# A change to a kernel

A Trainium2 kernel in Tile for eight cores. Each change is traced through the code before it is run; then its result is given, and at the end why.

## The inputs

From the reference program:

~~~python
D_MODEL = 1024
BATCH = 1
SEQ = 1024
DEPTH = 1
DEC_BATCH = 1
DEC_SEQ = 512
PAST_LEN = 128
A_HEADS = 8
A_HEAD_DIM = 128
A_WIDTH = A_HEADS * A_HEAD_DIM
B_WIDTH = D_MODEL
CONV_WIDTH = 3
CHUNK = 64
EPS = 1e-6
F_MIN = 1e-20
SPLIT_WIDTHS = (A_WIDTH, A_WIDTH, A_WIDTH, A_WIDTH, A_WIDTH, B_WIDTH, B_WIDTH, B_WIDTH, B_WIDTH, D_MODEL, D_MODEL)
PROJ_WIDTH = sum(SPLIT_WIDTHS)
SPLIT_POINTS = tuple(sum(SPLIT_WIDTHS[:j + 1]) for j in range(len(SPLIT_WIDTHS) - 1))
kernel_name = "hgrn2_shortconv_gated_hybrid_encoder"
_drawn_inputs = setup_float32
def setup_float32(seed: int = 0) -> dict:
    key = jax.random.key(0)
    ks = jax.random.split(key, 14)
    f32 = jnp.float32
    nrm = jax.random.normal
    return {
        "x_prompt": nrm(ks[0], (BATCH, SEQ, D_MODEL), f32),
        "x_sample": nrm(ks[1], (DEC_BATCH, DEC_SEQ, D_MODEL), f32),
        "norm_g": 1.0 + 0.05 * nrm(ks[2], (DEPTH, D_MODEL), f32),
        "w_in": nrm(ks[3], (DEPTH, D_MODEL, PROJ_WIDTH), f32) * (D_MODEL ** -0.5),
        "lb_fwd": 1.0 + 0.1 * nrm(ks[4], (DEPTH, A_WIDTH), f32),
        "lb_bwd": 1.0 + 0.1 * nrm(ks[5], (DEPTH, A_WIDTH), f32),
        "hnorm_g": 1.0 + 0.05 * nrm(ks[6], (DEPTH, A_WIDTH), f32),
        "conv_w": nrm(ks[7], (DEPTH, CONV_WIDTH, B_WIDTH), f32) * (CONV_WIDTH ** -0.5),
        "conv_b": 0.02 * nrm(ks[8], (DEPTH, B_WIDTH), f32),
        "w_a": nrm(ks[9], (DEPTH, A_WIDTH, D_MODEL), f32) * (A_WIDTH ** -0.5),
        "w_b": nrm(ks[10], (DEPTH, B_WIDTH, D_MODEL), f32) * (B_WIDTH ** -0.5),
        "w_o": nrm(ks[11], (DEPTH, D_MODEL, D_MODEL), f32) * (D_MODEL ** -0.5),
        "final_g": 1.0 + 0.05 * nrm(ks[12], (D_MODEL,), f32),
    }
def setup_float32(seed=0):
    import zlib
    import numpy as np
    out = dict(_drawn_inputs(seed))
    spreads = {}
    factors = {'hnorm_g': 3.718, 'conv_b': 8.0}
    for name, (base, spread) in spreads.items():
        noise = np.random.default_rng([zlib.crc32(name.encode()), seed]).standard_normal(out[name].shape)
        drawn = base * np.exp(spread * noise) if base else spread * noise
        out[name] = __import__('jax').numpy.asarray(drawn.astype(out[name].dtype))
    for name, factor in factors.items():
        out[name] = (out[name] * factor).astype(out[name].dtype)
    return out
def setup_inputs():
    return {k: jnp.asarray(v).astype(jnp.bfloat16) for k, v in setup_float32(0).items()}
~~~

## The kernel

This version passes the check below.

~~~python
from contextlib import ExitStack
import numpy as np
import concourse.bass as bass
from concourse import mybir
from concourse.libnrt import (PhysicalAddress, get_dma_mask_from_physical, logical_to_physical_core_id)
BF = mybir.dt.bfloat16
F32 = mybir.dt.float32
U8 = mybir.dt.uint8
ACT = mybir.ActivationFunctionType
ALU = mybir.AluOpType
ENG = mybir.EngineType
D = 1024
KT = 8
NWARM = 13
HI = 300
EPS = 1e-6
F_MIN = 1e-20
LEVELS = (1, 2, 4, 8, 16, 32, 64)
ALL = [list(range(8))]
S_Q, S_FF, S_FB, S_I, S_ZA, S_CB, S_CC, S_CX, S_ZB = range(9)
def input_shard_spec():
    return {"x_sample": (None, ("core_a", "core_b", "hbm"), None)}
def _ap(t, off, dims):
    a = t[:]
    return bass.AP(a.tensor, a.offset + off, [list(a.ap[0])] + [list(d) for d in dims])
def kernel(tc, ins, outs):
    nc = tc.nc
    masks_np = np.zeros((128, 5, 128), np.uint8)
    s_i = np.arange(128)[:, None]
    t_i = np.arange(128)[None, :]
    for li, b in enumerate(LEVELS[:5]):
        masks_np[:, li, :] = ((s_i // b) ^ 1) == (t_i // b)
    masks_d = nc.inline_tensor(masks_np, name="lvl_masks")
    quad_d = nc.inline_tensor(((s_i % 32) == (t_i % 32)).astype(np.float32), name="quad_c")
    groups = [(0, 0), (0, 512), (1, 0)]
    xin = (ins["x_prompt"], ins["x_sample"])
    with ExitStack() as es:
        cp = es.enter_context(tc.sbuf_pool(name="const", bufs=1))
        wp = es.enter_context(tc.sbuf_pool(name="work", bufs=2))
        pp = es.enter_context(tc.psum_pool(name="ps", bufs=2))
        es.enter_context(tc.manual_schedule(engines={ENG.PE, ENG.Pool, ENG.SP}))
        def scr(name):
            return wp.tile([128, 512], BF, name=name, tag="scr", bufs=7)
        def sc_tile(shape):
            return pp.tile(shape, F32, name="sc", bufs=3)
        hT = [cp.tile([128, KT, 512], BF, name=f"hT{g}", tag=f"hT{g}") for g in range(3)]
        g8 = cp.tile([KT, 128], BF, name="g8")
        nc.gpsimd.dma_start(out=g8[:], in_=ins["norm_g"][0].rearrange("(k p) -> k p", p=128))
        first = es.enter_context(ExitStack())
        cc = first.enter_context(tc.collective(replica_groups=ALL, shared_outs=[h[:] for h in hT], sems=4))
        def after(engine, tile_ap, dep_ap):
            engine.tensor_copy(tile_ap, dep_ap)
        xo_p = cp.tile([128, D], BF, name="xo_p")
        xo_s = cp.tile([128, D], BF, name="xo_s")
        start = es.enter_context(ExitStack())
        start.enter_context(tc.manual_schedule(engines={ENG.DVE, ENG.Activation}))
        pid = nc.sync.partition_id()
        neghalf = cp.tile([128, 4], F32, name="neghalf")
        warm = cp.tile([128, 4], BF, name="warm")
        gcol = cp.tile([128, KT], F32, name="gcol")
        ident = cp.tile([128, 128], BF, name="ident")
        w_g = [cp.tile([128, KT, D], BF, name=f"w_g{h}", tag=f"big{h}") for h in range(2)]
        wgv = ins["w_in"][0].rearrange("(k p) c -> p k c", p=128)
        NE = 4
        def load_early(e, k0, k1):
            e.dma_start(out=w_g[0][:, k0:k1, :NE * 128], in_=wgv[:, k0:k1, 9 * D:9 * D + NE * 128])
        nc.vector.memset(neghalf[:], -0.5)
        nc.scalar.dma_start(out=xo_s[:64], in_=xin[1][0])
        load_early(nc.scalar, 0, 1)
        nc.scalar.activation(warm[:], neghalf[:], ACT.Sigmoid)
        nc.sync.dma_start(out=xo_p[:], in_=xin[0][0].rearrange("(b t) d -> b t d", b=2)[:, bass.ds(pid * 64, 64), :])
        wv = ins["w_in"][0].rearrange("(k p) (s c) -> p k s c", p=128, s=11)
        w9 = [cp.tile([128, KT, 128], BF, name=f"w9_{s}", tag=f"w9_{s}") for s in range(9)]
        def load_w9(s, k0=0, k1=KT):
            nc.sync.dma_start(out=w9[s][:, k0:k1], in_=wv[:, k0:k1, s, bass.ds(pid * 128, 128)])
        ones = cp.tile([128, 128], BF, name="ones")
        epst = cp.tile([128, 1], F32, name="epst")
        zw = cp.tile([128, 512], BF, name="zw")
        nc.vector.memset(zw[:], 0.0)
        nc.vector.memset(ones[:], 1.0)
        nc.gpsimd.affine_select(out=ident[:], in_=ones[:], compare_op=ALU.is_equal, fill=0.0, base=0,
                                pattern=[[-1, 128]], channel_multiplier=1)
        nc.vector.memset(epst[:], EPS)
        nc.vector.memset(xo_s[64:], 0.0)
        wps = pp.tile([128, 512], F32, name="o", bufs=2)
        gps = pp.tile([128, KT], BF, name="o", bufs=2)
        for i in range(NWARM):
            nc.tensor.matmul(wps[:], zw[:, 0:128], zw[:], start=True, stop=True)
            if i == 4:
                nc.tensor.transpose(gps[:], g8[:], ident[:KT, :KT])
        nc.vector.tensor_scalar(gcol[:], gps[:], float(D) ** 0.5, None, ALU.mult)
        load_early(nc.sync, 1, 4)
        load_early(nc.sync, 4, 8)
        load_w9(S_Q)
        hme = [cp.tile([128, KT, 128], BF, name="hme_p"), cp.tile([128, KT, 64], BF, name="hme_s")]
        own = ((xo_p, 128), (xo_s, 64))
        xn = [wp.tile([128, D], BF, name="xn_p", tag="y1p", bufs=1), wp.tile([128, D], BF, name="xn_s", tag="y1s", bufs=1)]
        junk = wp.tile([128, D], BF, name="junk", bufs=1)
        ss = wp.tile([128, 3], F32, name="ss", bufs=1)
        rs = []
        halves = []
        for j in range(2):
            rs.append(wp.tile([128, 1], F32, name="rs", bufs=2))
            halves.append([pp.tile([128, 4, own[j][1]], BF, name="sc", bufs=3) if (j, h) != (1, 1) else
                           pp.tile([128, 4, 64], BF, name="pj", bufs=3) for h in range(2)])
        def x_rstd(j):
            n = own[j][1]
            ms = wp.tile([128, 1], F32, name="ms", bufs=2)
            if j == 0:
                nc.vector.tensor_scalar(ms[:n], ss[:n, 0:1], ss[:n, 1:2], EPS * D, ALU.add, ALU.add)
            else:
                nc.gpsimd.tensor_scalar(ms[:n], ss[:n, 2:3], EPS * D, None, ALU.add)
            nc.gpsimd.tensor_tensor(rs[j][:n], ms[:n], neghalf[:n, 0:1], ALU.pow)
        def x_scale(j, h, act=False):
            n = own[j][1]
            sl = slice(h * 512, (h + 1) * 512)
            if act:
                nc.scalar.activation(xn[j][:n, sl], own[j][0][:n, sl], ACT.Copy, scale=rs[j][:n])
            else:
                nc.vector.tensor_scalar(xn[j][:n, sl], own[j][0][:n, sl], rs[j][:n], None, ALU.mult)
        def x_turn(j):
            n = own[j][1]
            for k in range(KT):
                nc.tensor.transpose(halves[j][k // 4][:, k % 4, :], xn[j][:n, k * 128:(k + 1) * 128], ident[:n, :n])
        def x_evac(j, k0, nk):
            n = own[j][1]
            a = k0 % 4
            nc.vector.tensor_tensor(hme[j][:, k0:k0 + nk, :], halves[j][k0 // 4][:, a:a + nk],
                                    gcol[:, k0:k0 + nk].unsqueeze(2).to_broadcast([128, nk, n]), ALU.mult)
        def x_evac_act(j, k0, nk):
            for k in range(k0, k0 + nk):
                nc.scalar.activation(hme[j][:, k, :], halves[j][k // 4][:, k % 4, :], ACT.Copy, scale=gcol[:, k:k + 1])
        nc.scalar.activation(junk[:64], xo_s[:64], ACT.Square, accum_out=ss[:64, 2:3])
        x_rstd(1)
        nc.scalar.activation(junk[:, :512], xo_p[:, :512], ACT.Square, accum_out=ss[:, 0:1])
        nc.vector.scalar_tensor_tensor(junk[:, 512:], xo_p[:, 512:], 1.0, xo_p[:, 512:], ALU.mult, ALU.mult, accum_out=ss[:, 1:2])
        x_rstd(0)
        x_scale(1, 0)
        x_scale(1, 1, act=True)
        x_scale(0, 0)
        x_scale(0, 1)
        x_turn(1)
        x_turn(0)
        x_evac(0, 0, 2)
        x_evac(0, 2, 2)
        x_evac_act(0, 4, 4)
        after(nc.vector, w9[S_FF][:, 0, 0:1], hme[0][:, 0, 0:1])
        x_evac(1, 0, 4)
        x_evac(1, 4, 4)
        load_w9(S_FF, 0, 4)
        load_w9(S_FF, 4, 8)
        load_w9(S_FB)
        load_w9(S_I)
        masks = cp.tile([128, 5, 128], U8, name="masks")
        nc.sync.dma_start(out=masks[:], in_=masks_d[:, :, :])
        gates = [cp.tile([128, 16, 128], BF, name="gt_p"), cp.tile([128, 16, 64], BF, name="gt_s")]
        NT = (128, 64)
        OFF = (0, 128)
        def pj(shape):
            return pp.tile(shape, F32, name="pj", bufs=3)
        def u_gate(j, m0, nm):
            ps = pj([128, nm, NT[j]])
            for h in range(nm):
                m = m0 + h
                for k in range(KT):
                    nc.tensor.matmul(ps[:, h, :], w_g[m // 8][:, k, (m % 8) * 128:(m % 8 + 1) * 128],
                                     hme[j][:, k, :], start=(k == 0), stop=(k == KT - 1))
            nc.scalar.activation(gates[j][:, m0:m0 + nm, :], ps[:], ACT.Sigmoid)
        def bc(i, dst, src):
            return cc.remote_dma_broadcast_einops(dst, src, remote_sem=cc.sems[i], repeat="R p k t -> S p k (R t)")
        i0 = [bc(h, hT[0][:, h * 4:h * 4 + 4, :], hme[0][:, h * 4:h * 4 + 4, 0:64]) for h in range(2)]
        ps = pj([128, 4, 128])
        for ks in (range(2), range(2, 4), range(4, 8)):
            for m in range(4):
                for k in ks:
                    nc.tensor.matmul(ps[:, m, :], w_g[0][:, k, m * 128:(m + 1) * 128], hme[0][:, k, :],
                                     start=(k == 0 and m == 0), stop=(k == KT - 1 and m == 3))
        nc.scalar.activation(gates[0][:, 0:4, :], ps[:], ACT.Sigmoid)
        u_gate(1, 0, 4)
        start.close()
        hold = cp.tile([128, 4], BF, name="hold")
        nc.gpsimd.tensor_copy(hold[:, 0:1], w9[S_FF][:, 0, 0:1])
        i1 = bc(2, hT[1][:], hme[0][:, :, 64:128])
        i2 = bc(3, hT[2][:], hme[1][:])
        for h in range(2):
            cc.wait_inc(cc.sems[h], i0[h], acquire=[hT[0][:, h * 4:h * 4 + 4, :]])
        cc.wait_inc(cc.sems[2], i1, acquire=[hT[1][:]])
        cc.wait_inc(cc.sems[3], i2, acquire=[hT[2][:]])
        first.close()
        after(nc.vector, w9[S_CX][:, 0, 0:1], w9[S_FB][:, 0, 0:1])
        for s in (S_CX, S_CC, S_CB):
            load_w9(s)
        for h in range(2):
            nc.sync.dma_start(out=w_g[0][:, h * 4:h * 4 + 4, NE * 128:], in_=wgv[:, h * 4:h * 4 + 4, 9 * D + NE * 128:10 * D])
        gpid = nc.gpsimd.partition_id()
        hg = cp.tile([128, 1], F32, name="hg")
        cw = cp.tile([128, 3], F32, name="cw")
        cb = cp.tile([128, 1], F32, name="cb")
        nc.gpsimd.dma_start(out=cw[:], in_=ins["conv_w"][0].rearrange("t c -> c t")[bass.ds(gpid * 128, 128), :])
        nc.gpsimd.dma_start(out=cb[:], in_=ins["conv_b"][0, bass.ds(gpid * 128, 128)].rearrange("(p o) -> p o", o=1))
        nc.gpsimd.dma_start(out=hg[:], in_=ins["hnorm_g"][0, bass.ds(gpid * 128, 128)].rearrange("(p o) -> p o", o=1))
        for k in range(0, KT, 2):
            nc.sync.dma_start(out=w_g[1][:, k:k + 2], in_=wgv[:, k:k + 2, 10 * D:])
        for s in (S_ZB, S_ZA):
            load_w9(s)
        w_t = {}
        for n in ("w_b", "w_a"):
            w_t[n] = cp.tile([128, KT, D], BF, name=n)
            wd = ins[n][0].rearrange("(k p) c -> p k c", p=128)
            for k in range(0, KT, 2):
                nc.sync.dma_start(out=w_t[n][:, k:k + 2], in_=wd[:, k:k + 2])
        quad = cp.tile([128, 128], F32, name="quad")
        nc.sync.dma_start(out=quad[:], in_=quad_d[:, :])
        def proj(g, s):
            ps = pj([128, 512])
            for k in range(KT):
                nc.tensor.matmul(ps[:], w9[s][:, k, :], hT[g][:, k, :], start=(k == 0), stop=(k == KT - 1))
            return ps
        q_sb, Q, K, DL, v_sb, A, Ktok = {}, {}, {}, {}, {}, {}, {}
        def u_q(g):
            q_sb[g] = cp.tile([128, 512], BF, name=f"q{g}")
            nc.scalar.activation(q_sb[g][:], proj(g, S_Q)[:], ACT.Copy, scale=128.0 ** -0.5)
            Q[g] = cp.tile([128, 2, 512], BF, name=f"Q{g}")
            K[g] = cp.tile([128, 2, 512], BF, name=f"K{g}")
            DL[g] = {1: wp.tile([128, 2, 512], F32, name="D_1", bufs=2)}
        def u_f(g, s, di, ki):
            ps = proj(g, s)
            d = DL[g][1][:, di, :]
            nc.scalar.activation(d, ps[:], ACT.Sigmoid)
            nc.scalar.activation(K[g][:, ki, :], ps[:], ACT.Sigmoid, scale=-1.0)
            nc.vector.tensor_scalar(d, d, F_MIN, None, ALU.max)
            nc.vector.tensor_tensor(Q[g][:, di, :], q_sb[g][:], d, ALU.mult)
        kks = {}
        def u_kk(g):
            kks[g] = scr("kk")
            nc.vector.tensor_tensor(kks[g][:], K[g][:, 0, :], K[g][:, 1, :], ALU.add)
            d_next(g, 1)
        def u_v(g):
            u_kk(g)
            ps = pj([128, 4, 128])
            for i in range(4):
                for k in range(KT):
                    nc.tensor.matmul(ps[:, i, :], hT[g][:, k, i * 128:(i + 1) * 128], w9[S_I][:, k, :],
                                     start=(k == 0), stop=(k == KT - 1))
            v_sb[g] = cp.tile([128, 4, 128], BF, name=f"v{g}")
            nc.scalar.activation(v_sb[g][:], ps[:], ACT.Copy)
        cu = [cp.tile([128, 1026], BF, name="cu_p"), cp.tile([128, 514], BF, name="cu_s")]
        for seq, n in ((0, 1024), (1, 512)):
            nc.vector.memset(cu[seq][:, 0:1], 0.0)
            nc.vector.memset(cu[seq][:, n + 1:n + 2], 0.0)
        cx, cv = {}, {}
        ub = cp.tile([128, 8, 192], BF, name="ub")
        ua = [cp.tile([128, 8, 128], BF, name="ua_p"), cp.tile([128, 8, 64], BF, name="ua_s")]
        sza = {}
        def u_cx(g):
            cx[g] = scr("cx")
            nc.scalar.activation(cx[g][:], proj(g, S_CX)[:], ACT.Copy)
        def u_cc(g):
            seq, t0 = groups[g]
            nc.vector.tensor_tensor(cu[seq][:, 1 + t0:513 + t0], proj(g, S_CC)[:], cx[g][:], ALU.mult)
        def u_cb(g):
            seq, t0 = groups[g]
            u = cu[seq]
            t1 = wp.tile([128, 512], F32, name="cv1", bufs=1)
            nc.scalar.activation(t1[:], u[:, t0 + 1:t0 + 513], ACT.Identity, bias=cb[:], scale=cw[:, 1:2])
            nc.vector.scalar_tensor_tensor(t1[:], u[:, t0:t0 + 512], cw[:, 0:1], t1[:], ALU.mult, ALU.add)
            t3 = scr("cv3")
            nc.vector.scalar_tensor_tensor(t3[:], u[:, t0 + 2:t0 + 514], cw[:, 2:3], t1[:], ALU.mult, ALU.add)
            ps = proj(g, S_CB)
            cv[g] = scr("cv4")
            nc.vector.tensor_tensor(cv[g][:], ps[:], t3[:], ALU.mult)
        def u_zb(g):
            ps = proj(g, S_ZB)
            sg = scr("szb")
            nc.scalar.activation(sg[:], ps[:], ACT.Silu)
            r = lambda a: a.rearrange("p (a b) -> p a b", b=64)
            nc.vector.tensor_tensor(ub[:, :, g * 64:(g + 1) * 64], r(cv[g][:]), r(sg[:]), ALU.mult)
        def u_za(g):
            sza[g] = cp.tile([128, 512], BF, name=f"sza{g}")
            nc.scalar.activation(sza[g][:], proj(g, S_ZA)[:], ACT.Silu)
        def t_diag(g):
            kk = kks[g]
            sc = sc_tile([128, 4, 128])
            for c in range(4):
                sl = slice(c * 128, (c + 1) * 128)
                nc.tensor.matmul(sc[:, c, :], kk[:, sl], q_sb[g][:, sl], start=True, stop=True)
            A[g] = cp.tile([128, 4, 128], BF, name=f"A{g}")
            nc.scalar.activation(A[g][:], sc[:], ACT.Copy)
        def d_next(g, b):
            nb = 512 // b
            nxt = wp.tile([128, 2, nb // 2], F32, name=f"D_{2 * b}", bufs=2 if b < 64 else 3)
            v = DL[g][b][:].rearrange("p d (j two) -> p d j two", two=2)
            nc.vector.tensor_tensor(nxt[:], v[:, :, :, 0], v[:, :, :, 1], ALU.mult)
            DL[g][2 * b] = nxt
        def t_level(g, li):
            b = LEVELS[li]
            nb = 512 // b
            sc = sc_tile([128, 4, 128])
            for c in range(4):
                for p in range(2):
                    o = c * 128 + (1 - p) * b
                    nc.tensor.matmul(_ap(sc, o, [[2 * b, 64 // b], [1, b]]), K[g][:, p, c * 128:(c + 1) * 128],
                                     _ap(Q[g], (1 - p) * 512 + o, [[2 * b, 64 // b], [1, b]]), start=True, stop=True)
            dd = [[512 + b, 2], [2 * b, nb // 2], [1, b]]
            qm = _ap(DL[g][b], 1, [[nb - 1, 2], [2, nb // 2], [0, b]])
            km = _ap(DL[g][b], nb + 1, [[-(nb + 1), 2], [2, nb // 2], [0, b]])
            with tc.high_priority(offset=HI):
                nc.vector.tensor_tensor(_ap(Q[g], 0, dd), _ap(Q[g], 0, dd), qm, ALU.mult)
            nc.gpsimd.tensor_tensor(_ap(K[g], 0, dd), _ap(K[g], 0, dd), km, ALU.mult)
            if b < 64:
                with tc.high_priority(offset=HI):
                    d_next(g, 2 * b)
            if b <= 16:
                nc.vector.copy_predicated(A[g][:], masks[:, li, :].unsqueeze(1).to_broadcast([128, 4, 128]), sc[:])
            else:
                for i in range(128 // b):
                    rows = slice(i * b, (i + 1) * b)
                    cols = slice((i ^ 1) * b, ((i ^ 1) + 1) * b)
                    nc.scalar.activation(A[g][rows, :, cols], sc[rows, :, cols], ACT.Copy)
        def t_ktok(g):
            kt = pp.tile([128, 8, 128], BF, name="sc", bufs=3)
            for p in range(2):
                for c in range(4):
                    nc.tensor.transpose(kt[:, p * 4 + c, :], K[g][:, p, c * 128:(c + 1) * 128], ident[:])
            Ktok[g] = wp.tile([128, 8, 128], BF, name="Ktok", bufs=2)
            nc.scalar.activation(Ktok[g][:], kt[:], ACT.Copy)
        o_ps, S = {}, {}
        def t_av(g):
            o_ps[g] = pp.tile([128, 4, 128], F32, name="o", bufs=2)
            for c in range(4):
                nc.tensor.matmul(o_ps[g][:, c, :], v_sb[g][:, c, :], A[g][:, c, :], start=(c == 0), stop=False,
                                 skip_group_check=True)
        prevS = {}
        def t_state(g, p, first, last):
            t = sc_tile([128, 4, 128])
            order = list(range(4)) if p == 0 else list(range(3, -1, -1))
            if last:
                order_kv = order[:-1]
            else:
                order_kv = order
            for c in order_kv:
                nc.tensor.matmul(t[:, c, :], Ktok[g][:, p * 4 + c, :], v_sb[g][:, c, :], start=True, stop=True)
            if first:
                prevS[p] = None
            for c in order:
                S[g, c, p] = prevS[p]
                if c not in order_kv:
                    break
                new = wp.tile([128, 128], BF, name=f"S{p}", bufs=8)
                with tc.high_priority(offset=HI):
                    if prevS[p] is None:
                        nc.vector.tensor_copy(new[:], t[:, c, :])
                    else:
                        nc.vector.scalar_tensor_tensor(new[:], prevS[p][:], DL[g][128][:, 1 - p, c:c + 1], t[:, c, :],
                                                       ALU.mult, ALU.add)
                prevS[p] = new
        def t_inter(g):
            todo = [(c, p) for c in range(4) for p in range(2) if S[g, c, p] is not None]
            for n, (c, p) in enumerate(todo):
                nc.tensor.matmul(o_ps[g][:, c, :], S[g, c, p][:], Q[g][:, 1 - p, c * 128:(c + 1) * 128], start=False,
                                 stop=(n == len(todo) - 1), skip_group_check=True)
        ot, dg = {}, {}
        def t_o1(g):
            o = o_ps[g]
            sq = scr("sq")
            nc.scalar.activation(sq[:], o[:].rearrange("p a b -> p (a b)"), ACT.Square)
            ot[g] = scr("ot")
            nc.vector.scalar_tensor_tensor(ot[g][:], o[:].rearrange("p a b -> p (a b)"), hg[:], sza[g][:], ALU.mult, ALU.mult)
            sqs[g] = sq
        sqs = {}
        def t_ssq(g):
            sq = sqs[g]
            sp = sc_tile([128, 4])
            for c in range(4):
                nc.tensor.matmul(sp[:, c:c + 1], sq[:, c * 128:(c + 1) * 128], ones[:, 0:1], start=True, stop=True)
            ms = wp.tile([128, 4], F32, name="oms")
            nc.vector.tensor_scalar(ms[:], sp[:], 1.0 / 128, EPS, ALU.mult, ALU.add)
            rs = wp.tile([128, 4], F32, name="ors")
            nc.gpsimd.tensor_tensor(rs[:], ms[:], neghalf[:], ALU.pow)
            dg[g] = scr("dg")
            nc.vector.tensor_tensor(dg[g][:].rearrange("p (a b) -> p a b", a=4), ident[:].unsqueeze(1).to_broadcast([128, 4, 128]),
                                    rs[:].unsqueeze(2).to_broadcast([128, 4, 128]), ALU.mult)
        def t_o2(g):
            rb = sc_tile([128, 512])
            nc.tensor.matmul(rb[:], ones[:], dg[g][:], start=True, stop=True)
            dst = ua[0][:, :, g * 64:(g + 1) * 64] if g < 2 else ua[1][:]
            r = lambda a: a.rearrange("p (a b) -> p a b", b=64)
            nc.vector.tensor_tensor(dst, r(ot[g][:]), r(rb[:]), ALU.mult)
        ra = [cp.tile([128, 8, 128], BF, name="ra_p", tag="w9_0"), cp.tile([128, 8, 64], BF, name="ra_s", tag="w9_1")]
        rbp = cp.tile([128, 8, 192], BF, name="rb")
        for f in (u_q, lambda g: u_f(g, S_FF, 1, 0), lambda g: u_f(g, S_FB, 0, 1), u_v):
            f(0)
        P = 2.1
        U = lambda f, g: [(P, lambda: f(g))]
        pr = lambda g: U(u_q, g) + [(P, lambda: u_f(g, S_FF, 1, 0)), (P, lambda: u_f(g, S_FB, 0, 1))] + U(u_v, g)
        cxc = lambda g: U(u_cx, g) + U(u_cc, g)
        units = (pr(1) + cxc(0) + cxc(1) + pr(2) + U(u_cb, 0) + U(u_cb, 1) + cxc(2) + U(u_cb, 2) + U(u_za, 0) + U(u_za, 1)
                 + U(u_zb, 0) + U(u_zb, 1) + U(u_zb, 2) + U(u_za, 2))
        late = [(P / 2, lambda m=m: u_gate(0, m, 2)) for m in (4, 6, 8, 10, 12, 14)]
        sec = es.enter_context(ExitStack())
        box = {}
        def enter():
            box["cc"] = sec.enter_context(tc.collective(replica_groups=ALL, shared_outs=[ra[0][:], ra[1][:], rbp[:]], sems=3))
        def send(dst, src, i):
            cc = box["cc"]
            box[i] = cc.remote_dma_broadcast_einops(dst[:], src[:], remote_sem=cc.sems[i], rearrange="R p S f -> S p R f")
        def arrive(dst, i):
            box["cc"].wait_inc(box["cc"].sems[i], box[i], acquire=[dst[:]])
        clock = [0.0]
        def fill(until):
            while units and clock[0] + units[0][0] / 2 < until:
                c, f = units.pop(0)
                f()
                clock[0] += c
        STEP = 2.1
        now = 0.0
        extra = {
            8: [lambda: t_ktok(0)], 9: [lambda: t_av(0)], 10: [lambda: t_state(0, 0, True, False)],
            16: [lambda: t_ktok(1), enter], 17: [lambda: t_av(1)], 18: [lambda: t_state(1, 1, True, False)],
            19: [lambda: t_state(1, 0, False, True)], 20: [lambda: t_state(0, 1, False, True)],
            21: [lambda: t_inter(1), lambda: t_o1(1)], 22: [lambda: t_inter(0), lambda: t_o1(0), lambda: t_ssq(1)],
            23: [lambda: t_ssq(0), lambda: send(rbp, ub, 0)],
        }
        for i in range(24):
            g, l = divmod(i, 8)
            if l == 0:
                t_diag(g)
            else:
                t_level(g, l - 1)
            for f in extra.get(i, ()):
                f()
            now += STEP
            fill(now)
        w_t["w_o"] = [cp.tile([128, 4, D], BF, name=f"w_o{h}", tag=f"hT{h}") for h in range(2)]
        fin = {}
        def load_wo():
            for h in range(2):
                after(nc.gpsimd, w_t["w_o"][h][:, 0, 0:1], ua[0][:, 0, 0:1])
            wod = ins["w_o"][0].rearrange("(k p) c -> p k c", p=128)
            for h in range(2):
                for k in range(0, 4, 2):
                    nc.sync.dma_start(out=w_t["w_o"][h][:, k:k + 2], in_=wod[:, h * 4 + k:h * 4 + k + 2])
            fin["fg"] = fg = cp.tile([128, D], BF, name="fg", tag="w9_5")
            nc.sync.dma_start(out=fg[:], in_=ins["final_g"][:].unsqueeze(0).to_broadcast([128, D]))
            fin["fgs"] = fgs = cp.tile([128, 256], BF, name="fgs", tag="w9_6")
            for q in range(4):
                nc.sync.dma_start(out=fgs[q * 32:(q + 1) * 32],
                                  in_=ins["final_g"][q * 256:(q + 1) * 256].unsqueeze(0).to_broadcast([32, 256]))
        tb = [cp.tile([128, KT, 128], BF, name="tb_p", tag="w9_2"), cp.tile([128, KT, 64], BF, name="tb_s", tag="w9_3")]
        mg = [cp.tile([128, KT, 128], BF, name="mg_p", tag="w9_4"), cp.tile([128, KT, 64], BF, name="mg_s", tag="w9_7")]
        def u_pb(j, m0, nm):
            n = NT[j]
            ps = pj([128, nm, n])
            for h in range(nm):
                m = m0 + h
                for k in range(KT):
                    nc.tensor.matmul(ps[:, h, :], w_t["w_b"][:, k, m * 128:(m + 1) * 128], rbp[:, k, OFF[j]:OFF[j] + n],
                                     start=(k == 0), stop=(k == KT - 1))
            nc.vector.tensor_tensor(tb[j][:, m0:m0 + nm, :], ps[:], gates[j][:, 8 + m0:8 + m0 + nm, :], ALU.mult)
        def u_pa(j, m0, nm):
            n = NT[j]
            ps = pj([128, nm, n])
            for h in range(nm):
                m = m0 + h
                for k in range(KT):
                    nc.tensor.matmul(ps[:, h, :], w_t["w_a"][:, k, m * 128:(m + 1) * 128], ra[j][:, k, :],
                                     start=(k == 0), stop=(k == KT - 1))
            t = scr("mt")
            tv = _ap(t, 0, [[n, nm], [1, n]])
            nc.vector.tensor_tensor(tv, ps[:], gates[j][:, m0:m0 + nm, :], ALU.mult)
            nc.vector.tensor_tensor(mg[j][:, m0:m0 + nm, :], tv, tb[j][:, m0:m0 + nm, :], ALU.add)
        wo = lambda k, sl: w_t["w_o"][k // 4][:, k % 4, sl]
        units += late
        def more():
            units.pop(0)[1]()
        more()
        t_ktok(2)
        more()
        t_o2(1)
        t_o2(0)
        send(ra[0], ua[0], 1)
        load_wo()
        more()
        t_av(2)
        t_state(2, 0, True, True)
        more()
        t_state(2, 1, True, True)
        more()
        t_inter(2)
        t_o1(2)
        more()
        t_ssq(2)
        u_gate(1, 4, 4)
        arrive(rbp, 0)
        u_pb(0, 0, 4)
        t_o2(2)
        yall = [cp.tile([128, 8, D], BF, name="yall_p", tag="big0")]
        yall += [cp.tile([128, 2, D], BF, name=f"yall_s{a}", tag=("hT2", "ys1")[a]) for a in range(2)]
        y = [cp.tile([128, D], BF, name="y_p", tag="w9_8")] + [cp.tile([128, 256], BF, name=f"y_s{a}") for a in range(2)]
        send(ra[1], ua[1], 2)
        arrive(ra[0], 1)
        u_pb(0, 4, 4)
        u_pa(0, 0, 4)
        u_pa(0, 4, 4)
        arrive(ra[1], 2)
        sec.close()
        cc = sec.enter_context(tc.collective(replica_groups=ALL, shared_outs=[t[:] for t in yall], sems=8))
        ssq = wp.tile([128, 2], F32, name="ssq")
        yp = []
        for h in range(2):
            sl = slice(h * 512, (h + 1) * 512)
            ps = pp.tile([128, 512], F32, name="o", bufs=2)
            nc.tensor.matmul(ps[:], ident[:], xo_p[:, sl], start=True, stop=False)
            for k in range(KT):
                nc.tensor.matmul(ps[:], mg[0][:, k, :], wo(k, sl), start=False, stop=(k == KT - 1))
            jk = scr("jk")
            nc.scalar.activation(jk[:], ps[:], ACT.Square, accum_out=ssq[:, h:h + 1])
            yp.append(ps)
        st = wp.tile([128, 1], F32, name="st")
        nc.vector.tensor_tensor(st[:], ssq[:, 0:1], ssq[:, 1:2], ALU.add)
        nc.vector.tensor_scalar(st[:], st[:], 1.0 / D, EPS, ALU.mult, ALU.add)
        rs = wp.tile([128, 1], F32, name="yrs")
        nc.gpsimd.tensor_tensor(rs[:], st[:], neghalf[:, 0:1], ALU.pow)
        for h in range(2):
            sl = slice(h * 512, (h + 1) * 512)
            nc.vector.scalar_tensor_tensor(y[0][:, sl], yp[h][:], rs[:], fin["fg"][:, sl], ALU.mult, ALU.mult)
        def to_rank0(cc, sends, sems, store):
            for arm in tc.SwitchCoreId([ENG.Pool, ENG.SP], n=256):
                r = arm.logical % 8
                chip = [logical_to_physical_core_id(arm.logical - r + i, arm.node_id_4) for i in range(8)]
                dst = PhysicalAddress.from_phys(chip[0])
                for moves, sem in zip(sends, sems):
                    pieces = [([src], [bass.Dst(to, rid=arm.pa.rid, pnc=dst.pnc, write_sem=sem.sem)]) for to, src in moves(r)]
                    cc.remote_dma_fused([bass.RemoteDMATransfer(
                        dma_engine_mask=get_dma_mask_from_physical(chip[r], chip[0]), pieces=pieces)])
                if r == 0:
                    n = sum(get_dma_mask_from_physical(c, chip[0]).bit_count() for c in chip)
                    for h, sem in enumerate(sems):
                        cc.wait_inc(sem, n, acquire=[store(h)])
                        store(h, True)
        def part_p(i):
            h, b = divmod(i, 2)
            return b, slice(h * 512, (h + 1) * 512)
        def moves_p(i):
            b, sl = part_p(i)
            return lambda r: [(yall[0][(r % 2) * 64:(r % 2 + 1) * 64, b * 4 + r // 2, sl], y[0][b * 64:(b + 1) * 64, sl])]
        def store_p(i, go=False):
            b, sl = part_p(i)
            part = yall[0][:, b * 4:b * 4 + 4, sl]
            if go:
                nc.sync.dma_start(out=outs[0][0].rearrange("(b j p) f -> b p j f", b=2, p=128)[b, :, :, sl], in_=part)
            return part
        def moves_s(i):
            a, c = divmod(i, 2)
            return lambda r: [(yall[1 + a][(r % 4) * 32:(r % 4 + 1) * 32, r // 4, q * 256:(q + 1) * 256],
                               y[1 + a][q * 32:(q + 1) * 32, :]) for q in (2 * c, 2 * c + 1)]
        def store_s(i, go=False):
            a, c = divmod(i, 2)
            part = yall[1 + a][:, :, c * 512:(c + 1) * 512]
            if go:
                o = outs[1][0].rearrange("(j p a) f -> a p j f", a=2, p=128)
                nc.sync.dma_start(out=o[a, :, :, c * 512:(c + 1) * 512], in_=part)
            return part
        to_rank0(cc, [moves_p(i) for i in range(4)], cc.sems[0:4], store_p)
        u_gate(1, 8, 4)
        u_gate(1, 12, 4)
        u_pb(1, 0, 4)
        u_pb(1, 4, 4)
        u_pa(1, 0, 4)
        u_pa(1, 4, 4)
        nc.scalar.activation(warm[:, 0:1], gates[1][:, 15, 0:1], ACT.Sqrt)
        yg, sps, sums = [], [], []
        def y_sum(a):
            sp = sc_tile([128, 1])
            nc.tensor.matmul(sp[:], quad[:], sums[a][:], start=True, stop=True)
            sps.append(sp)
        def y_out(a):
            sd = wp.tile([128, 1], F32, name="sts")
            nc.scalar.activation(sd[:], sps[a][:], ACT.Sqrt, scale=1.0 / D, bias=epst[:])
            rs = wp.tile([128, 1], F32, name="yrss")
            nc.vector.reciprocal(rs[:], sd[:])
            nc.vector.tensor_scalar(y[1 + a][:], yg[a][:], rs[:], None, ALU.mult)
        for a in range(2):
            ps = pj([128, 256])
            rows = slice(a, 64, 2)
            for k in range(-1, KT):
                if a == 1 and k == 4:
                    y_sum(0)
                    y_out(0)
                for q in range(4):
                    cols = slice(q * 256, (q + 1) * 256)
                    if k < 0:
                        nc.tensor.matmul(ps[q * 32:(q + 1) * 32], ident[:, rows], xo_s[:, cols], start=True, stop=False,
                                         skip_group_check=True)
                    else:
                        nc.tensor.matmul(ps[q * 32:(q + 1) * 32], mg[1][:, k, rows], wo(k, cols), start=False,
                                         stop=(k == KT - 1), skip_group_check=True)
            sums.append(wp.tile([128, 1], F32, name="ssqs"))
            jk = scr("jk")
            nc.scalar.activation(jk[:, :256], ps[:], ACT.Square, accum_out=sums[a][:])
            yg.append(wp.tile([128, 256], F32, name="yg", bufs=2))
            nc.vector.tensor_tensor(yg[a][:], ps[:], fin["fgs"][:], ALU.mult)
        y_sum(1)
        y_out(1)
        to_rank0(cc, [moves_s(i) for i in range(4)], cc.sems[4:8], store_s)
        sec.close()
~~~

## The check

Each version is built for the chip and then run in the instruction-level simulator with its race detector on. The run must end, and the outputs must be finite and agree with the reference within bounds. A version can fail by a data race, a semaphore race, a deadlock, NaN or inf, wrong values, a read of memory that it has not written, or a refusal by the build. The simulator fills memory that was never written with NaN and refuses most reads of bytes that still belong to an earlier tile. Tile gives a tile its slot at its first write; tiles of one tag take their slots in the order in which the code first writes them, while other ready work may be reordered; a deadlock over slots is found when the kernel is built.

## Change 1, to the kernel above

~~~diff
--- before.py
+++ after.py
@@ -220,7 +220,7 @@
         def u_q(g):
             q_sb[g] = cp.tile([128, 512], BF, name=f"q{g}")
             nc.scalar.activation(q_sb[g][:], proj(g, S_Q)[:], ACT.Copy, scale=128.0 ** -0.5)
-            Q[g] = cp.tile([128, 2, 512], BF, name=f"Q{g}")
+            Q[g] = cp.tile([128, 2, 512], BF, name=f"Q{g}", tag=f"Q{g}")
             K[g] = cp.tile([128, 2, 512], BF, name=f"K{g}")
             DL[g] = {1: wp.tile([128, 2, 512], F32, name="D_1", bufs=2)}
         def u_f(g, s, di, ki):
@@ -490,7 +490,6 @@
         t_o1(2)
         more()
         t_ssq(2)
-        u_gate(1, 4, 4)
         arrive(rbp, 0)
         u_pb(0, 0, 4)
         t_o2(2)
@@ -506,7 +505,7 @@
         sec.close()
         cc = sec.enter_context(tc.collective(replica_groups=ALL, shared_outs=[t[:] for t in yall], sems=8))
         ssq = wp.tile([128, 2], F32, name="ssq")
-        yp = []
+        yp = [cp.tile([128, 512], F32, name=f"yp{h}", tag=f"Q{h}") for h in range(2)]
         for h in range(2):
             sl = slice(h * 512, (h + 1) * 512)
             ps = pp.tile([128, 512], F32, name="o", bufs=2)
@@ -515,15 +514,14 @@
                 nc.tensor.matmul(ps[:], mg[0][:, k, :], wo(k, sl), start=False, stop=(k == KT - 1))
             jk = scr("jk")
             nc.scalar.activation(jk[:], ps[:], ACT.Square, accum_out=ssq[:, h:h + 1])
-            yp.append(ps)
+            nc.vector.scalar_tensor_tensor(yp[h][:], ps[:], float(D) ** 0.5, fin["fg"][:, sl], ALU.mult, ALU.mult)
         st = wp.tile([128, 1], F32, name="st")
-        nc.vector.tensor_tensor(st[:], ssq[:, 0:1], ssq[:, 1:2], ALU.add)
-        nc.vector.tensor_scalar(st[:], st[:], 1.0 / D, EPS, ALU.mult, ALU.add)
+        nc.vector.tensor_scalar(st[:], ssq[:, 0:1], ssq[:, 1:2], EPS * D, ALU.add, ALU.add)
         rs = wp.tile([128, 1], F32, name="yrs")
         nc.gpsimd.tensor_tensor(rs[:], st[:], neghalf[:, 0:1], ALU.pow)
         for h in range(2):
             sl = slice(h * 512, (h + 1) * 512)
-            nc.vector.scalar_tensor_tensor(y[0][:, sl], yp[h][:], rs[:], fin["fg"][:, sl], ALU.mult, ALU.mult)
+            nc.vector.tensor_scalar(y[0][:, sl], yp[h][:], rs[:], None, ALU.mult)
         def to_rank0(cc, sends, sems, store):
             for arm in tc.SwitchCoreId([ENG.Pool, ENG.SP], n=256):
                 r = arm.logical % 8
@@ -562,6 +560,7 @@
                 nc.sync.dma_start(out=o[a, :, :, c * 512:(c + 1) * 512], in_=part)
             return part
         to_rank0(cc, [moves_p(i) for i in range(4)], cc.sems[0:4], store_p)
+        u_gate(1, 4, 4)
         u_gate(1, 8, 4)
         u_gate(1, 12, 4)
         u_pb(1, 0, 4)
@@ -572,7 +571,9 @@
         yg, sps, sums = [], [], []
         def y_sum(a):
             sp = sc_tile([128, 1])
-            nc.tensor.matmul(sp[:], quad[:], sums[a][:], start=True, stop=True)
+            for q in range(4):
+                part = slice(q * 32, (q + 1) * 32)
+                nc.tensor.matmul(sp[part], quad[:, part], sums[a][:], start=True, stop=True, skip_group_check=True)
             sps.append(sp)
         def y_out(a):
             sd = wp.tile([128, 1], F32, name="sts")
@@ -580,26 +581,36 @@
             rs = wp.tile([128, 1], F32, name="yrss")
             nc.vector.reciprocal(rs[:], sd[:])
             nc.vector.tensor_scalar(y[1 + a][:], yg[a][:], rs[:], None, ALU.mult)
-        for a in range(2):
-            ps = pj([128, 256])
+        yps = [pj([128, 256]) for a in range(2)]
+        def y_mm(a, k):
             rows = slice(a, 64, 2)
-            for k in range(-1, KT):
-                if a == 1 and k == 4:
-                    y_sum(0)
-                    y_out(0)
-                for q in range(4):
-                    cols = slice(q * 256, (q + 1) * 256)
-                    if k < 0:
-                        nc.tensor.matmul(ps[q * 32:(q + 1) * 32], ident[:, rows], xo_s[:, cols], start=True, stop=False,
-                                         skip_group_check=True)
-                    else:
-                        nc.tensor.matmul(ps[q * 32:(q + 1) * 32], mg[1][:, k, rows], wo(k, cols), start=False,
-                                         stop=(k == KT - 1), skip_group_check=True)
+            for q in range(4):
+                cols = slice(q * 256, (q + 1) * 256)
+                if k < 0:
+                    lhs, rhs = ident[:, rows], xo_s[:, cols]
+                else:
+                    lhs, rhs = mg[1][:, k, rows], wo(k, cols)
+                nc.tensor.matmul(yps[a][q * 32:(q + 1) * 32], lhs, rhs, start=(k < 0), stop=(k == KT - 1),
+                                 skip_group_check=True)
+        def y_sq(a):
             sums.append(wp.tile([128, 1], F32, name="ssqs"))
             jk = scr("jk")
-            nc.scalar.activation(jk[:, :256], ps[:], ACT.Square, accum_out=sums[a][:])
+            nc.scalar.activation(jk[:, :256], yps[a][:], ACT.Square, accum_out=sums[a][:])
             yg.append(wp.tile([128, 256], F32, name="yg", bufs=2))
-            nc.vector.tensor_tensor(yg[a][:], ps[:], fin["fgs"][:], ALU.mult)
+            nc.vector.tensor_tensor(yg[a][:], yps[a][:], fin["fgs"][:], ALU.mult)
+        for k in range(-1, 4):
+            y_mm(0, k)
+        for k in range(-1, 1):
+            y_mm(1, k)
+        for k in range(4, KT):
+            y_mm(0, k)
+        y_sq(0)
+        for k in range(1, KT):
+            if k == 6:
+                y_sum(0)
+                y_out(0)
+            y_mm(1, k)
+        y_sq(1)
         y_sum(1)
         y_out(1)
         to_rank0(cc, [moves_s(i) for i in range(4)], cc.sems[4:8], store_s)
~~~

### Trace

1. The hunks, in order.
 - Q tiles get an explicit tag `Q{g}`.
 - `u_gate(1, 4, 4)` leaves its place before `arrive(rbp, 0)`.
 - `yp` becomes two F32 SBUF tiles under tags Q0 and Q1.
 - The prompt output norm changes: a sqrt(D) scale is folded into `yp`, `st` becomes one instruction, and `y[0]` is scaled by `rs`.
 - `u_gate(1, 4, 4)` returns after the first `to_rank0`.
 - `y_sum` becomes four 32-column matmuls.
 - The sample output loop becomes `y_mm` and `y_sq` over two `pj` tiles held together.

2. Slots Q0 and Q1. Q is 2 × 512 × 2 = 2048 bytes per partition, and `yp` is 512 × 4 = 2048, so nothing grows. Is Q still needed when `yp` is written? The last reads of Q[0] and Q[1] are in `t_inter(0)` and `t_inter(1)` at i = 22 and 21, and `t_level` touches them only before that. Those PE reads come long before the prompt output matmuls. Q[2] has its own tag, Q2. Both halves of `yp` are written by `nc.vector.scalar_tensor_tensor(yp[h][:], ps[:], ...)` before the scaling loop reads them.

3. Arithmetic. The old result was ps·fg·(sum/D + EPS)^-0.5. The new one is ps·32·fg·(sum + 1024·EPS)^-0.5. Since sum + D·EPS = D·(sum/D + EPS), its power -0.5 is 1/32 of the old factor, so the two agree. The `st` form (tensor, pointer scalar add, immediate add) uses two F32 columns of `ssq`, both written by the Squares' `accum_out`. The DVE op has one PSUM input, `ps`, and one SBUF input, `fg`. Pool touches only SBUF (`st`, `neghalf`).

4. Bank access in the prompt loop. ACT's Square and the new DVE op both read the same "o" bank. The Trainium skill says that two engines reading one bank and quadrant together collide. Both go through the same tile, and Tile serializes a same-bank pair of engines. The suspicion closes there.

5. `y_sum`. For q = 0, `quad[:, 0:32]` is [128, 32] and `sums` is [128, 1], so the output is `sp[0:32]`; for q = 3 it is `sp[96:128]`. Output i of each part is the sum over s with s % 32 == i, as before. Could one `start=True` damage another part? The Trainium skill puts the cleared region at one bank times the written quadrants, and the four quadrants are disjoint. Nothing accumulates afterwards. All 128 rows are written before ACT reads `sps[a]`.

6. Sample matmuls. For a = 0, k runs -1..3 and then 4..7. For a = 1, it runs -1, 0, then 1..5, the `y_sum(0)` pair, then 6, 7. Each covers nine steps, starts at k = -1 and stops at k = 7. `yps[0]` is first written before `yps[1]`, and `pj` has three slots whose older holders are drained by DVE multiplies. The two interleaved groups sit in different banks. `y_sq(0)` appends `sums[0]` and `yg[0]` before k == 6 uses them; `y_sq(1)` precedes `y_sum(1)`. No missing write here.

7. The moved gate. `u_gate(1, 4, 4)` writes `gates[1][:, 4:8]`. Its first consumer is `u_pa(1, 4, 4)`, which follows it, so the destination is in time.

8. Its weight operand is `w_g[m // 8]`. For m = 4, 5, 6, 7 that is `w_g[0]`, columns 512 to 1023. `w_g[0]` has `tag=f"big{h}"`, that is big0, in a pool with one buffer. `yall[0]` is declared `tag="big0"`. The gates left after the send in the old code, m = 8..15, use `w_g[1]` under big1. Every old read of `w_g[0]` (the `late` units 4 and 6 and this gate among them) preceded the `yall` section. Now 4 × 8 = 32 PE reads of `w_g[0]` are coded after `shared_outs=[t[:] for t in yall]` and after the four `moves_p` sends into `yall[0]`.

9. Can these reads see `yall` bytes? A tile's release depends on all its accessors, so big0 cannot be handed over until the late gate has read it. That points away from stale data and toward waiting: `yall[0]` must wait for PE work coded after the collective's entry and after the Switch block on Pool and SP.

10. Does that wait close a cycle? On plain data edges, PE reaches the gate after the prompt matmuls, which need `ident`, `xo_p`, `mg` and `w_o`, none made by Pool after the entry. The gate's `pj` slot is freed by DVE. On data edges alone PE could run ahead and release big0.

11. The order that remains is the builder's. PE, Pool and SP are under `manual_schedule`, and the entry and `SwitchCoreId` lie between the slot request and the last reader. A conditional block is scheduled as one unit. If the entry and the Switch must be placed before the code that follows them, the entry needs big0, big0 needs the gate, and the gate comes after the Switch: a slot cycle found at build. If PE's list is independent, the entry merely waits longer. The printed lines do not show which; the old placement, which kept the big0 gates ahead of the section, fits the first reading.

12. Weighing. The norm algebra, Q reuse, quadrant sums and loop split all close. The one exposed access is `w_g[0]` read after its slot is promised to `yall[0]`. Stale bytes are held off by the release rule, so if the change fails it most likely does so as a slot deadlock at build. A pass remains quite possible, through PE running ahead of Pool's entry. The forecast is a deadlock, with moderate confidence.

Verdict before the run: it deadlocks (chance of passing: 42 in 100).

### Result

The version passed the check.

## Why change 1 passed

A near version was refused by the build:

~~~text
ValueError: Not enough space for pool "work" with 45.625 kb per partition, max_allocated=0 in MemoryType.SB. There was 44.65625 kb per partition left
Pool allocated at kernel.py:61
~~~

From that version to this one:

~~~diff
--- before.py
+++ after.py
@@ -221,5 +221,5 @@
             q_sb[g] = cp.tile([128, 512], BF, name=f"q{g}")
             nc.scalar.activation(q_sb[g][:], proj(g, S_Q)[:], ACT.Copy, scale=128.0 ** -0.5)
-            Q[g] = cp.tile([128, 2, 512], BF, name=f"Q{g}")
+            Q[g] = cp.tile([128, 2, 512], BF, name=f"Q{g}", tag=f"Q{g}")
             K[g] = cp.tile([128, 2, 512], BF, name=f"K{g}")
             DL[g] = {1: wp.tile([128, 2, 512], F32, name="D_1", bufs=2)}
@@ -506,5 +506,5 @@
         cc = sec.enter_context(tc.collective(replica_groups=ALL, shared_outs=[t[:] for t in yall], sems=8))
         ssq = wp.tile([128, 2], F32, name="ssq")
-        yp = wp.tile([128, D], F32, name="yp", bufs=1)
+        yp = [cp.tile([128, 512], F32, name=f"yp{h}", tag=f"Q{h}") for h in range(2)]
         for h in range(2):
             sl = slice(h * 512, (h + 1) * 512)
@@ -515,5 +515,5 @@
             jk = scr("jk")
             nc.scalar.activation(jk[:], ps[:], ACT.Square, accum_out=ssq[:, h:h + 1])
-            nc.vector.scalar_tensor_tensor(yp[:, sl], ps[:], float(D) ** 0.5, fin["fg"][:, sl], ALU.mult, ALU.mult)
+            nc.vector.scalar_tensor_tensor(yp[h][:], ps[:], float(D) ** 0.5, fin["fg"][:, sl], ALU.mult, ALU.mult)
         st = wp.tile([128, 1], F32, name="st")
         nc.vector.tensor_scalar(st[:], ssq[:, 0:1], ssq[:, 1:2], EPS * D, ALU.add, ALU.add)
@@ -522,5 +522,5 @@
         for h in range(2):
             sl = slice(h * 512, (h + 1) * 512)
-            nc.vector.tensor_scalar(y[0][:, sl], yp[:, sl], rs[:], None, ALU.mult)
+            nc.vector.tensor_scalar(y[0][:, sl], yp[h][:], rs[:], None, ALU.mult)
         def to_rank0(cc, sends, sems, store):
             for arm in tc.SwitchCoreId([ENG.Pool, ENG.SP], n=256):
~~~

The closest constraint was SBUF space. In the near version, `yp = wp.tile([128, D], F32, name="yp", bufs=1)` adds 1024 × 4 = 4096 bytes per partition to pool "work". The message asks for 45.625 kb with 44.65625 left, 0.96875 kb (992 bytes) too much. Without `yp` the pool needs 41.625 kb, if nothing else in it differs.

This version stores `yp` as two halves under `tag=f"Q{h}"`. Each half is 512 × 4 = 2048 bytes, exactly the size of Q[0] or Q[1] (2 × 512 × 2), so nothing grows. The rule is that a pool must fit in the space left, as the message says, and that, in a pool with one buffer, tiles of one tag share a slot unless they pass a `bufs=` of their own. The reuse is safe because `t_inter(1)` and `t_inter(0)`, at i = 21 and 22, are the last readers of those Q tiles, long before `yp[h]` is written.

The moved `u_gate(1, 4, 4)` reads `w_g[0]`, whose tag big0 `yall[0]` takes over. That only makes the new holder wait for PE. The gate reads `w_g[0]` and `hme[1]`, and its `pj` slot is freed by the multiply that ends `u_pb(0, 4, 4)`; nothing there, nor in the prompt output matmuls that PE runs before the gate, needs the new collective, so no cycle forms.

On a chip. No chip run of this version is shown, and a pass in the simulator leaves that open.

The trace in hindsight. Step 11 went wrong. It said "If the entry and the Switch must be placed before the code that follows them" and made a cycle out of that, although step 10 had already found that PE "could run ahead and release big0". The assumption was that the Switch holds PE. The printed line names its engines: `tc.SwitchCoreId([ENG.Pool, ENG.SP], n=256)`, and PE is not among them. The `cc.wait_inc` inside the arm holds no engine by default; it delays later accesses to its `acquire=` buffers, here parts of `yall[0]`, which the gate does not touch. Reading the old position of the gate as a sign that it had to stay there was not evidence.

Step 12 therefore ranked an unsupported deadlock above a traced acyclic order. Step 2 counted the bytes and the last reads of Q correctly. The other counts checked (nine matmul steps per half, 32 gate reads of `w_g[0]`) hold.

To carry over. When a read moves past the point where its tile's slot is promised to a later tile, list what the reading engine itself waits for and which engines the intervening Switch names before calling a slot deadlock. When a new buffer is placed under an old tag, compare its bytes with the old tile's and find the old tile's last reader.
